# Two-layer modulated trunk: RWKV mixing, top-k sparse attention, gated FFNs

A Trainium2 kernel in Tile, and a series of changes to it. Each change is traced through the code, then its result is given.

The kernel runs two layers over 1024 tokens in two halves of 512: layer 0 mixes tokens with a chunked RWKV recurrence, layer 1 with top-k sparse attention, and each ends in a gated feed-forward part. Most projection weights arrive by DMA in "wst" tiles, are split into high and low float32r parts, and are multiplied on the Tensor engine as three products that accumulate in PSUM. The modulation vectors are computed in twelve groups of four columns per layer into `modf`, transposed by `ada_done` into the layer's DRAM tile in `modd`, and read back by `ln_tiles`. Python generators, advanced by `take` at fixed points of the projection loops, place much of this side work between the matmuls. Tiles of one tag share a fixed number of slots, and every read waits for the writes to the same bytes that the code issued earlier.

## The inputs

The reference program's inputs, by name, type and shape:

~~~text
x: float32 [1, 1024, 1024]
c: float32 [1, 1024]
ada_w: float32 [2, 1024, 6144]
ada_b: float32 [2, 6144]
ln_g: float32 [2, 2, 1024]
ln_b: float32 [2, 2, 1024]
ffn_w_in: float32 [2, 1024, 5632]
ffn_w_out: float32 [2, 2816, 1024]
rwkv_mu: float32 [1, 6, 1024]
rwkv_w_rkv: float32 [1, 3, 1024, 1024]
rwkv_w0: float32 [1, 1024]
rwkv_w1: float32 [1, 1024, 64]
rwkv_w2: float32 [1, 64, 1024]
rwkv_a0: float32 [1, 1024]
rwkv_a1: float32 [1, 1024, 64]
rwkv_a2: float32 [1, 64, 1024]
rwkv_v0: float32 [0, 1024]
rwkv_v1: float32 [0, 1024, 32]
rwkv_v2: float32 [0, 32, 1024]
rwkv_g1: float32 [1, 1024, 160]
rwkv_g2: float32 [1, 160, 1024]
rwkv_k_k: float32 [1, 1024]
rwkv_k_a: float32 [1, 1024]
rwkv_r_k: float32 [1, 16, 64]
rwkv_lnx_g: float32 [1, 1024]
rwkv_lnx_b: float32 [1, 1024]
rwkv_w_out: float32 [1, 1024, 1024]
dsa_w_in: float32 [1, 1024, 1736]
dsa_kv_norm: float32 [1, 128]
dsa_w_uk: float32 [1, 16, 64, 128]
dsa_w_uv: float32 [1, 16, 128, 64]
dsa_w_out: float32 [1, 1024, 1024]
rel_bias: float32 [32, 16]
~~~

## The kernel

This version passes the check below. Parts that the changes do not touch are left out, as marked.

~~~python
import math
from contextlib import ExitStack
import numpy as np
import concourse.bass as bass
import concourse.tile as tile
from concourse import mybir
from concourse._compat import with_exitstack
F32 = mybir.dt.float32
F32R = mybir.dt.float32r
BF16 = mybir.dt.bfloat16
I32 = mybir.dt.int32
I16 = mybir.dt.int16
AF = mybir.ActivationFunctionType
OP = mybir.AluOpType
AX = mybir.AxisListType
PSUM = bass.MemoryType.PSUM
P = 128
T = 1024
D = 1024
KT = D // P
HN = 512
NTT = HN // P
FH = 2816
FT = FH // P
LAG = 3
MH = 3
C0 = 9
RST = 4
GA = (1, 3, 5)
NH = 4
HPS = 4
KAPPA = math.exp(-0.5)
ALPHA = 4.0 ** 0.25
LN_EPS = 1e-5
GN_EPS = 64e-5
RMS_EPS = 1e-6
NEG = -1.0e30
LOWEST = -3.0e38
TOPK = 256
C_ID, C_CEN, C_M, C_M64, C_RST, C_CS, C_CN, C_BLK, C_E4 = 0, 128, 256, 512, 576, 640, 768, 896, 1024
C_ALL = 1025
def constants():
# ... lines 43 to 67 left out
    return a, oh
def dap(ap, off, dims):
    return bass.AP(tensor=ap.tensor, offset=ap.offset + off, ap=[list(d) for d in dims])
@with_exitstack
def trunk(ctx, tc, a, out):
    nc = tc.nc
    S = ctx.enter_context
    def pool(st, name, bufs=1, space=None, side=None):
        kw = {} if space is None else {"space": space}
        if side:
            kw["side"] = side
        return st.enter_context(tc.tile_pool(name=name, bufs=bufs, reuse_waits="tile", **kw))
    cp = pool(ctx, "const")
    wp = pool(ctx, "w")
    cur = []
    def banks(st, name, **bufs):
        cur.append((pool(st, name, space=PSUM), bufs))
        st.callback(cur.pop)
    def psx(tag):
        p, bufs = cur[-1]
        return p.tile([P, 512], F32, tag=tag, bufs=bufs[tag], name="ps" + tag)
# ... lines 89 to 91 left out
    V = nc.vector
    A = nc.scalar
    G = nc.gpsimd
    dma = nc.sync.dma_start
    dma2 = nc.gpsimd.dma_start
    def act(o, i, f=AF.Identity, **kw):
        return A.activation(o, i, f, **kw)
    lastv, lastg = [None], [None]
    def sub(eng, lo, x, hi):
        i = eng.tensor_tensor(lo, x, hi.bitcast(F32), op=OP.subtract)
        (lastv if eng is V else lastg)[0] = i
    def hilo(hi, lo, x, eng=G):
        V.tensor_scalar(hi, x, 1.0, None, op0=OP.mult)
        sub(eng, lo, x, hi)
    def gmul(o, x, y):
        G.tensor_tensor(o, x, y, op=OP.mult)
    cst = cp.tile([P, C_ALL], F32, name="cst")
# ... lines 109 to 111 left out
    vf = cp.tile([P, NV1 + NV2 + 48], F32, name="vf")
    modf = cp.tile([P, 2, 48], F32, name="modf")
    sa = ExitStack()
    banks(sa, "psA", t=2,u=1,g=3,l=2)
    csr = cp.tile([P, 8, 32], F32, name="csr")
    st0 = wp.tile([P, 1024], F32, tag="wst", bufs=3, name="wst")
# ... lines 118 to 120 left out
    dma(cst, a["cst"])
    act(s8, c8, AF.Silu)
    pt = psu()
    nc.tensor.transpose(pt[:, 0:8], s8, ident[:8, :8])
    V.tensor_copy(csr, pt[:, 0:8, None].to_broadcast([P, 8, 32]))
    def vec_loads():
        rows = lambda nm, off, k: dap(a[nm], off, [[P, k], [1, P]])
        yield dma(r1[0:48, :], rows("rwkv_mu", 0, 48))
        yield dma(r2[64:112, :], rows("ada_b", 0, 48))
# ... lines 130 to 153 left out
    ommu = cp.tile([P, 48], F32, name="ommu")
    omka = cp.tile([P, 8], F32, name="omka")
    ones = cp.tile([P, 1], F32, name="ones")
    V.memset(ones, 1.0)
    mhalf = cp.tile([P, 8], F32, name="mhalf")
    V.memset(mhalf, -0.5)
    gne = cp.tile([P, 1], F32, name="gne")
# ... lines 161 to 163 left out
    def wst():
        return wp.tile([P, 1024], F32, tag="wst", bufs=3, name="wst")
    def split(st, n=1024, step=512):
        hi, lo = [], []
        for c in range(0, n, step):
            m = min(step, n - c)
            h_ = wp.tile([P, 512], F32R, tag="whi", bufs=6, name="whi")
            l_ = wp.tile([P, 512], F32R, tag="wlo", bufs=6, name="wlo")
            A.copy(h_[:, :m], st[:, c:c + m])
            sub(low[0], l_[:, :m], st[:, c:c + m], h_[:, :m])
            low.append(low.pop(0))
            hi.append(h_)
            lo.append(l_)
        return hi, lo
    def wcols(w, off, ld, ncol=P):
        st = wst()
        dma(st[:, :KT * ncol].rearrange("p (k n) -> p k n", n=ncol), dap(w, off, [[ld, P], [P * ld, KT], [1, ncol]]))
        kp = 512 // ncol
        hi, lo = split(st, KT * ncol, kp * ncol)
        v = lambda t: [t[k // kp][:, k % kp * ncol:k % kp * ncol + ncol] for k in range(KT)]
        return v(hi), v(lo)
    def wrows(w, k0, nk, col, ld, perm=False):
        st = wst()
        st3 = st[:, :nk * 512].rearrange("p (k n) -> p k n", n=512)
        if perm:
            for b in range(2):
                dma(st3[64 * b:64 * b + 64], dap(w, (k0 + b) * P * ld + col, [[ld, 64], [64 * ld, 2], [1, 512]]))
        else:
            dma(st3, dap(w, k0 * P * ld + col, [[ld, P], [P * ld, nk], [1, 512]]))
        hi, lo = split(st, nk * 512)
        return hi, lo
    def mm3(o, lh, ll, rh, rl, first, last):
        mm(o, lh, rh, start=first, stop=False)
        mm(o, lh, rl, start=False, stop=False)
        mm(o, ll, rh, start=False, stop=last)
    bank = ["g"]
    def proj_fm(w, off, ld, xhi, xlo, ncol=P, c=slice(0, 512)):
        wh, wl = wcols(w, off, ld, ncol)
        o = psx(bank[0])
        for k in range(KT):
            mm3(o[:ncol, c], wh[k], wl[k], xhi[k][:, c], xlo[k][:, c], k == 0, k == KT - 1)
        return o
    modd = [tc.dram_tile([48, P], F32, name=f"modd{l}") for l in range(2)]
    def ada_mm(o, st, k0):
        for i, s_ in enumerate(st):
            k = k0 + i
            q = 32 * (k % 4)
            mm(o[q:q + 32, :], csr[:, k, :], s_, start=k < 4, stop=k >= 4, skip_group_check=True)
    def ada_out(l, j, o, tmp):
        pm = tmp()
        A.copy(pm, o)
        mp = pst()
        for i in range(4):
            mm(mp[:, i:i + 1], pm[:, i * P:(i + 1) * P], e4, start=i == 0, stop=True, skip_group_check=True)
        V.tensor_tensor(modf[:, l, j * 4:j * 4 + 4], mp[:, 0:4], adb[l][:, j * 4:j * 4 + 4], op=OP.add)
    def ada(l, j0, j1, stage, tmp):
        for j in range(j0, j1):
            o = psx("l")
            for k2 in range(4):
                st = stage()
                dma(st.rearrange("p (k n) -> p k n", n=512),
                    dap(a["ada_w"], l * D * 6 * D + 2 * k2 * P * 6 * D + j * 512, [[6 * D, P], [P * 6 * D, 2], [1, 512]]))
                ada_mm(o, (st[:, 0:512], st[:, 512:1024]), 2 * k2)
                if k2 < 3:
                    yield
            ada_out(l, j, o, tmp)
            yield
    def take(gen, n=1000):
        for _ in range(n):
            if next(gen, gen) is gen:
                return
    es = [slice(0, 64), slice(64, 128)]
    def weave(ga, na, gb, nb):
        ia = ib = 0
        while ga or gb:
            if ga and (not gb or ia * nb <= ib * na):
                ia += 1
                ga = None if next(ga, ga) is ga else ga
# ... lines 242 to 244 left out
    def ada_v(l, j, stage, tmp):
        acc = tmp()
        for k2 in range(4):
            st = stage()
            dma(st.rearrange("p (k n) -> p k n", n=512),
                dap(a["ada_w"], l * D * 6 * D + 2 * k2 * P * 6 * D + j * 512, [[6 * D, P], [P * 6 * D, 2], [1, 512]]))
            for i in range(2):
                k = 2 * k2 + i
                if k == 0:
                    V.tensor_scalar(acc, st[:, 0:512], csr[:, 0, 0:1], None, op0=OP.mult)
                else:
                    V.scalar_tensor_tensor(acc, st[:, i * 512:i * 512 + 512], csr[:, k, 0:1], acc, op0=OP.mult, op1=OP.add)
        mp = pst()
        for i in range(4):
            mm(mp[:, i:i + 1], acc[:, i * P:(i + 1) * P], ones, start=i == 0, stop=True, skip_group_check=True)
        V.tensor_tensor(modf[:, l, j * 4:j * 4 + 4], mp[:, 0:4], adb[l][:, j * 4:j * 4 + 4], op=OP.add)
    def ada_done(l, tmp, c0=0, c1=48):
        pt = pst()
        n = c1 - c0
        nc.tensor.transpose(pt[:n, :P], modf[:, l, c0:c1], ident)
        r = tmp()[:n, :P]
        V.tensor_copy(r, pt[:n, :P])
        dma(modd[l][c0:c1, :], r)
    hsc = cp.tile([P, 4, 8], F32, name="hsc")
    hbi = cp.tile([P, 4, 8], F32, name="hbi")
    def hin_vec(l, s):
        i = 2 * l + s
        sh = modf[:, l, 24 * s:24 * s + 8]
        sc = modf[:, l, 24 * s + 8:24 * s + 16]
        pl, p_s = (i - 1) // 2, (i - 1) % 2
        V.scalar_tensor_tensor(hsc[:, i, :], sc, 1.0, lng(pl, p_s), op0=OP.add, op1=OP.mult)
        V.scalar_tensor_tensor(hbi[:, i, :], sc, 1.0, lnb(pl, p_s), op0=OP.add, op1=OP.mult)
        V.tensor_tensor(hbi[:, i, :], hbi[:, i, :], sh, op=OP.add)
    BW = 384
    bsd = tc.dram_tile([16, P * (BW + 1)], F32, name="bsd")
    def bias_table(tile_):
        st, gr = wst(), tile_()[0:16, 0:BW]
        rb_, oh_ = st[0:32, 0:16], st[0:32, 128:512]
        dma(rb_, a["rel_bias"])
        dma(oh_, a["onehot"])
        o = pst()
        mm(o[:16, 0:BW], rb_, oh_, start=True, stop=True)
        V.tensor_copy(gr, o[:16, 0:BW])
        for q in range(0, P, 16):
            yield dma(bsd.rearrange("h (q i) -> h q i", i=BW + 1)[:, q:q + 16, 0:BW], gr[:, None, :].to_broadcast([16, 16, BW]))
# ... lines 290 to 298 left out
    def g2_order():
        for e in range(2):
            for b in range(2):
                dma(dap(g2d, e * P + b * 64, [[D, 160], [256, 4], [1, 64]]), dap(a["rwkv_g2"], e * 64 + b * P, [[D, 160], [256, 4], [1, 64]]))
    f1 = cp.tile([P, KT, 16], F32, name="f1")
    f2 = cp.tile([P, KT, 16], F32, name="f2")
    hcar = cp.tile([P, KT], F32, name="hcar")
    def ptile(p1, tag="tmp", bufs=7):
        return p1.tile([P, HN], F32, tag=tag, bufs=bufs, name=tag)
# ... lines 308 to 319 left out
    def rwkv_head(hf, p1, pr, res, xq=None):
        h = [p1.tile([P, 513], F32, tag="h", bufs=8, name="h") for _ in range(KT)]
# ... lines 322 to 326 left out
        lr = lambda: pr.tile([P, 1024], F32, tag="lr", bufs=2, name="lr")
# ... lines 328 to 332 left out
        gb_ = pr.tile([P, KT, 32], F32, tag="lr2", name="lr2")
# ... lines 334 to 381 left out
    def rwkv_proj(hf, p1, head, between, betweenv):
# ... lines 383 to 385 left out
        def mix2(m, hook=None):
            hi, lo = [], []
            for ft in range(KT):
# ... lines 389 to 391 left out
                hi.append(p1.tile([P, HN], F32R, tag="xs", bufs=20, name="xs"))
                lo.append(p1.tile([P, HN], F32R, tag="xs", bufs=20, name="xs"))
# ... lines 394 to 399 left out
        def low_rank_in():
            res = []
            for t, nm in ((tw, "rwkv_w2"), (ta, "rwkv_a2")):
                xs = [p1.tile([P, HN], F32R, tag="xs", bufs=20, name="xs") for _ in range(2)]
# ... lines 404 to 406 left out
                for c in range(0, D, 512):
                    h_ = wp.tile([P, 512], F32R, tag="whi", bufs=6, name="whi")
# ... lines 409 to 414 left out
        def low_rank_out(lw, la):
            def prod(xs, w, _, ft):
                o = psx("l")
                w_ = w[ft // 4][:, ft % 4 * P:ft % 4 * P + P]
                mm(o, w_, xs[0], start=True, stop=False)
                mm(o, w_, xs[1], start=False, stop=True)
                return o
            for ft in range(KT):
# ... lines 423 to 426 left out
                av.append(p1.tile([P, HN], F32, tag="ak", bufs=16, name="av"))
# ... lines 428 to 431 left out
                d = p1.tile([P, 8, 65], F32, tag="d", bufs=8, name="d")
# ... lines 433 to 435 left out
        def spill(arr, t):
            if arr in "bk":
                for e in range(2):
                    dma(bkd[hf][64 * e:64 * e + 64, spill.ft, "bk".index(arr) ^ e, :], t[64 * e:64 * e + 64, :])
            else:
                dma(vad[hf][:, "var".index(arr), spill.ft, :], t)
# ... lines 442 to 446 left out
        def k_act(fts):
# ... lines 448 to 451 left out
            with tc.issue_after(last.ins):
                for ft in fts:
                    act(rn[ft], rn[ft], AF.Exp, scale=-0.5)
                    em.append(p1.tile([P, 8, 65], F32, tag="em", bufs=2, name="em"))
                    act(em[ft], dd[ft], AF.Exp, scale=KAPPA)
                    sig[0] = act(dd[ft], dd[ft], AF.Exp, scale=-KAPPA)
        def k_rests(fts):
            k_act(fts)
            for ft in fts:
                k_rest(ft, em[ft])
# ... lines 462 to 489 left out
        for ft in range(KT):
            o = proj_fm(a["rwkv_w_rkv"], D * D + ft * P, D, xh, xl)
            kt.append(p1.tile([P, HN], F32, tag="ak", bufs=16, name="kt"))
# ... lines 493 to 530 left out
    def tinv_dve(hf, tp):
        for b in range(2):
            n_ = tp.tile([P, 32, 32], F32, tag="tn", name="tn")
            x_ = tp.tile([P, 32, 32], F32, tag="tx", name="tx")
            for c in range(8):
                dma2(n_[16 * c:16 * c + 16], dap(nsd[hf], b * (32 * HN + 32) + c * 64, [[64 * HN, 16], [HN, 32], [1, 32]]))
            V.memset(x_, 0.0)
            V.memset(x_.rearrange("p a b -> p (a b)")[:, 0:1024:33], 1.0)
            for s in range(31):
                m = 31 - s
                t_ = tp.tile([P, 256], F32, tag="tt", bufs=1, name="tt")
                tv = t_[:, :m * (s + 1)].rearrange("p (t j) -> p t j", j=s + 1)
                V.tensor_tensor(tv, n_[:, s + 1:32, s, None].to_broadcast([P, m, s + 1]),
                                x_[:, s, None, 0:s + 1].to_broadcast([P, m, s + 1]), op=OP.mult)
                V.tensor_tensor(x_[:, s + 1:32, 0:s + 1], x_[:, s + 1:32, 0:s + 1], tv, op=OP.add)
                yield
            if b == 0:
                dma2(t1d[hf], x_)
            xt = tp.tile([P, 32, 32], F32, tag="tn", name="tn")
            V.tensor_copy(xt, x_.rearrange("p t j -> p j t"))
            dma2(dap(tsd[hf], b * (32 * 64 + 32), [[4096, P], [64, 32], [1, 32]]), xt)
            yield
    def tinv_merge(hf, g, tp):
        n1, t1, t2 = (tp.tile([P, 8, 32], F32, tag=f"m{i}", name=f"m{i}") for i in range(3))
        qs = [slice(32 * q, 32 * q + 32) for q in range(4)]
        for q in range(4):
            uq = g * 32 + q * 8
            dma2(n1[qs[q]], dap(nsd[hf], (uq % 16 * 64 + 32) * HN + uq // 16 * 64, [[HN, 32], [64 * HN, 8], [1, 32]]))
            dma2(t1[qs[q]], dap(t1d[hf], uq * 1024, [[32, 32], [1024, 8], [1, 32]]))
            dma2(t2[qs[q]], dap(tsd[hf], uq * 4096 + 32 * 64 + 32, [[64, 32], [4096, 8], [1, 32]]))
        for lh in (n1, t1):
            r_ = tp.tile([P, 8, 32], F32, tag="mr", bufs=2, name="mr")
# ... lines 563 to 568 left out
        for q in range(4):
            dma2(dap(tsd[hf], (g * 32 + q * 8) * 4096 + 32, [[64, 32], [4096, 8], [1, 32]]), r_[qs[q]])
    sc0 = ExitStack()
    def load_bkar(hf, c, cbk, car):
        t = slice(c * 64, c * 64 + 64)
        fl = lambda v: v.rearrange("p a f t -> p (a f) t")
        dma(fl(cbk), fl(bkd[hf][:, :, :, t]))
        for e in range(2):
            dma(fl(car[64 * e:64 * e + 64, :, :, e, :]), fl(vad[hf][64 * e:64 * e + 64, 1:3, :, t]))
    with ExitStack() as st:
        tpA = pool(st, "tinvA", side="right")
        p1 = pool(st, "proj", side="right")
        heads = [[], []]
        xq = [[], []]
# ... lines 583 to 585 left out
        def first_chunk():
            sr.close()
            p = pool(sc0, "chunk0")
            c0.append((p.tile([P, KT, 2, 64], F32, name="ctbk0"), p.tile([P, 2, KT, 2, 64], F32, name="ctar0")))
            cbk, car = c0[0]
            G.memset(car[64:128, :, :, 0, :], 0.0)
            G.memset(car[0:64, :, :, 1, :], 0.0)
            load_bkar(0, 0, cbk, car)
        hg = [rwkv_head(hf, p1, pr, heads[hf], xq) for hf in range(2)]
        ti = [tinv_dve(hf, tpA) for hf in range(2)]
        tmp_ = lambda: ptile(p1)
        ad = ada(0, 4, 10, wst, tmp_)
        def betweenv(i):
            take(ti[1], 4)
            if i % 2:
                tinv_merge(0, i // 2, tpA)
        def between0(i):
            if i < 8:
                take(ad, 2)
            if 8 <= i < 16:
                take(hg[1], 1)
        def between1(i):
            if i == C0:
                first_chunk()
            if i < 8:
                take(ti[0], 9)
                take(ad, 1)
            elif i < 16:
                if i == 9:
                    g2_order()
                if i > 8:
                    take(ti[1], 9)
                if i == 15:
                    take(ad)
                    ada_done(0, tmp_, 0, 40)
                    hin_vec(0, 1)
            else:
                take(ti[1])
        n1, vl = [0], vec_loads()
        def first(src):
            n1[0] += 1
            t = ptile(p1, "ak", 16) if n1[0] <= 16 else p1.tile([P, HN], F32R, tag="xs", bufs=20, name="xs").bitcast(F32)
            dma(t, src)
            take(vl, 1)
            return t
        def ada_tiles(j):
            return [first(dap(a["ada_w"], k * P * 6 * D + j * 512, [[6 * D, P], [1, 512]])) for k in range(KT)]
        def x_tiles(q):
            xq[q] += [first(a["x"][0, tt * P:tt * P + P, q * 512:q * 512 + 512]) for tt in range(NTT)]
        def ada_first(js, ws):
            for j, w in zip(js, ws):
                o = psx("g")
                ada_mm(o, w, 0)
                ada_out(0, j, o, tmp_)
            c = slice(js[0] * 4, js[0] * 4 + 4)
            V.tensor_scalar(hsc[:, 0, c], modf[:, 0, js[1] * 4:js[1] * 4 + 4], 1.0, None, op0=OP.add)
            V.tensor_copy(hbi[:, 0, c], modf[:, 0, js[0] * 4:js[0] * 4 + 4])
        ws = [ada_tiles(0)]
        x_tiles(0)
        ws.append(ada_tiles(2))
        take(hg[0], 1)
        ws += [ada_tiles(1), ada_tiles(3)]
        x_tiles(1)
# ... lines 649 to 662 left out
    def ln_tiles(l, s, big):
        g = gbp.tile([P, D], F32, tag="G", name="G")
        dma(g, dap(modd[l], (24 * s + 16) * P, [[0, P], [1, D]]))
        if 2 * l + s == 0:
            return g, None, None
        i = 2 * l + s - 1
        lg, lb = big(), big()
        dma(lg, dap(a["ln_g"], i * D, [[0, P], [1, D]]))
        dma(lb, dap(a["ln_b"], i * D, [[0, P], [1, D]]))
        V.tensor_scalar(lg, lg, ALPHA, None, op0=OP.mult)
        V.tensor_scalar(lb, lb, ALPHA, None, op0=OP.mult)
        return g, lg, lb
    def resid(l, s, hf, tt, lnt, r=None):
        held = r is not None
        if not held:
            r = p2.tile([P, D], F32, tag="R", bufs=2, name="R") if l + s == 0 else rtile()
# ... lines 679 to 688 left out
    def evac_y(r, o, n, lnt, tp):
        t = tp()
        V.scalar_tensor_tensor(t, lnt[0][:, n * 512:n * 512 + 512], 1.0, o, op0=OP.add, op1=OP.mult)
        V.tensor_tensor(r[:, n * 512:n * 512 + 512], r[:, n * 512:n * 512 + 512], t, op=OP.add)
    def layernorm(l, s, hf, tt, r, tp, eng=V):
        st6 = tp.tile([P, 2, 6], F32, tag="st6", bufs=2, name="st6")
        for n in range(2):
            V.bn_stats(st6[:, n, :], r[:, n * 512:n * 512 + 512])
        mv = tp.tile([P, 4], F32, tag="mv", bufs=2, name="mv")
# ... lines 698 to 712 left out
    NK = [(n, k2) for n in range(2) for k2 in range(KT // 2)]
    def out_pair(w, l, s, hf, q, xh, xl, c, lnt, rr, tp, bk, perm=False, order=NK):
        c = [slice(c + i * P, c + i * P + P) for i in range(2)]
        o = {}
        for n, k2 in order:
# ... lines 718 to 725 left out
            if k2 == KT // 2 - 1:
                for i in range(2):
                    evac_y(rr[2 * q + i], o[n][i], n, lnt, lambda: tp.tile([P, 512], F32, tag="yt", bufs=2, name="yt"))
# ... lines 729 to 731 left out
    def hint():
        return hp.tile([P, HN], F32R, tag="hin", bufs=16, name="hin")
    def hf32():
        return hp.tile([P, HN], F32, tag="hf32", bufs=2, name="hf32")
    def big():
        return bp[0].tile([P, D], F32, tag="z4", bufs=8, name="z4")
    bp = []
    def rtile():
        return rz.tile([P, D], F32, tag="R", bufs=4, name="R")
    def hin_prep(i, hf, zt=None, hook=None):
# ... lines 742 to 747 left out
        for ft in range(KT):
# ... lines 749 to 753 left out
            t = hp.tile([P, HN], F32, tag="hf32", bufs=2, name="hf32")
# ... lines 755 to 760 left out
    def hin_pair(i, q, zt, hi, lo):
        for f0 in range(0, KT, 2):
# ... lines 763 to 766 left out
            for f in range(2):
                ft, c, o = f0 + f, slice(q * 256, q * 256 + 256), pt[:, f * 256:f * 256 + 256]
                t = hp.tile([P, HN], F32, tag="hf32", bufs=2, name="hf32")[:, 0:256]
# ... lines 770 to 776 left out
    if True:
        pc = pool(sc, "core")
        yq_tile = lambda: p2.tile([P, KT, 256], F32, tag="yq", bufs=2, name="yq")
        yqs = {0: yq_tile()}
        uv, ttp, ctv = [], [], []
        for i in range(2):
            uv.append(pc.tile([P, 2, KT, 64], F32, name=f"uv{i}"))
            ttp.append(pc.tile([P, KT, 2, 64], F32, name=f"ttp{i}"))
            ctv.append(pc.tile([P, KT, 64], F32, name=f"ctv{i}"))
            if i == 0:
                lz = [pc.tile([P, KT, 2, 64], F32, name="lz0")]
                first_g1 = [pc.tile([P, 2, P], F32, tag="g10", bufs=4, name="g1") for _ in range(4)]
                first_bk = [pc.tile([P, 4, 2, 64], F32, tag="bk0", bufs=2, name="bk") for _ in range(2)]
        s_cur = pc.tile([P, KT, 64], F32, tag="S", bufs=2, name="S")
        lz.append(pc.tile([P, KT, 2, 64], F32, name="lz1"))
        c0.append((pc.tile([P, KT, 2, 64], F32, name="ctbk1"), pc.tile([P, 2, KT, 2, 64], F32, name="ctar1")))
# ... lines 793 to 800 left out
        def load_chunk(hf, c):
            (cbk, cv, car), tt_ = ct[c % 2], ttp[c % 2]
            dma(cv, vad[hf][:, 0, :, c * 64:c * 64 + 64])
            if hf + c:
                load_bkar(hf, c, cbk, car)
            for e in range(2):
                for r, j in ((0, 0), (32, 32)):
                    last = dma(tt_[64 * e + r:64 * e + r + 32, :, e, j:],
                               dap(tsd[hf], (c * 16 + e) * 4096 + r * 64 + j, [[64, 32], [2 * 4096, KT], [1, 64 - j]]))
            return last
        def pre_chunk(hf, c):
            (cbk, cv, car), w_, l_ = ct[c % 2], uv[c % 2], lz[c % 2]
            for e in range(2):
                G.tensor_copy(l_[64 * e:64 * e + 64, :, e, :], car[64 * e:64 * e + 64, 0, :, e, :])
            g1 = []
            for p in range(0, KT, 2):
                o = psg().rearrange("p (i x e t) -> p i x e t", i=2, x=2, e=2)
                for i in range(2):
                    for e in range(2):
                        mm(o[:, i, :, e, :], cbk[:, p + i].rearrange("p a t -> p (a t)"), car[:, :, p + i, e, :], start=True, stop=True)
                g = first_g1.pop() if first_g1 else pc.tile([P, 2, P], F32, tag=f"g1{c % 2}", bufs=4, name="g1")
                for e in range(2):
                    r = slice(64 * (1 - e), 64 * (1 - e) + 64)
                    V.tensor_tensor(l_[r, p:p + 2, e, :], o[r, :, 0, e, :],
                                    cst[r, None, C_M + 64 * e:C_M + 64 * e + 64].to_broadcast([64, 2, 64]), op=OP.mult)
                V.tensor_tensor(g, o[:, :, 1].rearrange("p i e t -> p i (e t)"), mask_r, op=OP.mult)
                g1.append(g)
            bk = []
            for p in range(0, KT, 4):
                o = pst()
                for i in range(4):
                    nc.tensor.transpose(o[:, i * P:i * P + P], cbk[:, p + i].rearrange("p a t -> p (a t)"), ident)
                b = first_bk.pop() if first_bk else pc.tile([P, 4, 2, 64], F32, tag=f"bk{c % 2}", bufs=2, name="bk")
                A.copy(b.rearrange("p a e j -> p (a e j)"), o)
                bk.append(b)
            o = pst()
            for p in range(KT):
                for e in range(2):
                    r0 = 64 * (1 - e)
                    mm(o[r0:r0 + 64, p * 64:p * 64 + 64], cv[:, p, :], cst[:, C_CEN + 64 * e:C_CEN + 64 * e + 64],
                       start=True, stop=True)
            for e in range(2):
                r0 = 64 * (1 - e)
                A.copy(w_[r0:r0 + 64, e].rearrange("p a i -> p (a i)"), o[r0:r0 + 64, :])
            return g1, bk
        def chain_chunk(hf, c, g1, bk, yq, state):
# ... lines 847 to 854 left out
            zs = pc.tile([P, KT, 64], F32, tag=f"zs{c % 2}", bufs=1, name="zs")
# ... lines 856 to 863 left out
            if gc < 15:
# ... lines 865 to 868 left out
                s_new = pc.tile([P, KT, 64], F32, tag="S", bufs=2, name="S")
                fac = pc.tile([P, KT], F32, tag="fac", bufs=2, name="fac")
# ... lines 871 to 886 left out
        def norm(o, y3, yn=None):
            sq = p2.tile([P, KT, 64], F32, tag="sq", bufs=1, name="sq")
            act(sq.rearrange("p a i -> p (a i)"), o, AF.Square)
            rv = p2.tile([P, KT], F32, tag="rv", bufs=2, name="rv")
# ... lines 891 to 893 left out
            yn = yn or p2.tile([P, KT, 64], F32, tag="yn", bufs=1, name="yn")
# ... lines 895 to 899 left out
        def post_q(hf, q, yq, oh, ol):
            t0 = q * 256
            sg = p2.tile([P, 2, 256], F32, tag="sg", bufs=1, name="sg")
            dma(sg[:, 0, :], sgd[hf][0:128, t0:t0 + 256])
            dma(sg[0:96, 1, :], dap(sgd[hf], 128 * HN + t0, [[0, 3], [HN, 32], [1, 256]]))
            sh, sl = (p2.tile([P, 2, 256], F32R, tag=nm, bufs=1, name=nm) for nm in ("sgh", "sgl"))
# ... lines 906 to 915 left out
            for c in range(0, D, 512):
                h_ = wp.tile([P, 512], F32R, tag="whi", bufs=6, name="whi")
# ... lines 918 to 921 left out
            for ft in range(KT):
                if ft % 2 == 0:
                    bo = p2.tile([P, 2, 256], F32, tag="bo", bufs=3, name="bo")
# ... lines 925 to 929 left out
                r2 = p2.tile([P, 256], F32, tag="r2", bufs=2, name="r2")
                V.scalar_tensor_tensor(r2, yq[:, ft, :], lxg[:, ft:ft + 1], bo[:, ft % 2, :], op0=OP.mult, op1=OP.add)
                V.scalar_tensor_tensor(r2, r2, lxb[:, ft:ft + 1], o, op0=OP.add, op1=OP.mult)
                oh.append(p2.tile([P, 256], F32R, tag="oq", bufs=16, name="oq"))
                ol.append(p2.tile([P, 256], F32R, tag="oq", bufs=16, name="oq"))
# ... lines 935 to 938 left out
        def tail(hf, q, yq):
            oh, ol = [], []
            yield from post_q(hf, q, yq, oh, ol)
            if q == 0:
                lnt[hf] = ln_tiles(0, 0, None)
            rr = {2 * q + i: resid(0, 0, hf, 2 * q + i, lnt[hf]) for i in range(2)}
            yield from out_pair(a["rwkv_w_out"], 0, 0, hf, q, oh, ol, 0, lnt[hf], rr, p2, (otag[0] * 2, otag[0] * 2), True)
# ... lines 946 to 949 left out
        def back(n=1, keep=0):
            with tc.issue_after(gate[0].ins):
                for _ in range(n):
                    while len(bg) > keep and next(bg[0], bg) is bg:
                        bg.pop(0)
# ... lines 955 to 958 left out
        for gc in range(17):
# ... lines 960 to 966 left out
            if gc == 16:
                (o, y3), = prev
                yr = p2.tile([P, KT, 64], F32, tag="yn", bufs=1, name="yn")
# ... lines 970 to 973 left out
            if gc == 14:
                zt = [rtile() for _ in range(NTT)]
                for tt in range(NTT):
                    dma(zt[tt], zd[0][0][tt * P:tt * P + P, :])
            if gc and c % 4 == 0:
                q = gc // 4 - 1
                bg.append(tail(q // 2, q % 2, yqs[q]))
            if gc < 15:
                pre = pre_chunk((gc + 1) // 8, (gc + 1) % 8)
            if gc < 14:
                ld = load_chunk((gc + 2) // 8, (gc + 2) % 8)
                if gc == 1:
                    gate[0] = ld
            if 1 <= gc < 5:
                tinv_merge(1, gc - 1, pc)
# ... lines 989 to 996 left out
    def rest(gate):
        for _ in range(RST):
            if bg and next(bg[0], bg) is bg:
                bg.pop()
                s2.close()
                bp.append(pool(ctx, "big", side="right"))
    FG = ((0, 8), (8, 15), (15, 22))
    NPAIR = 5
    bt = []
    def ffn(l, hfs, zt, step=lambda gate: None, x=None, pairs=False):
        with ExitStack() as st:
            tp = pool(st, f"ffn{l}{hfs[0]}")
            yt = lambda: tp.tile([P, 512], F32, tag="yt", bufs=2, name="yt")
            win, wo = a["ffn_w_in"], a["ffn_w_out"]
            bi, bo_ = l * D * 2 * FH, l * FH * D
            def gate_up(j, c, h_, l_):
                og = proj_fm(win, bi + j * P, 2 * FH, *x, c=c)
                sl = tp.tile([P, HN], F32, tag="sl", bufs=2, name="sl")
                act(sl[:, c], og[:, c], AF.Silu)
                ou = proj_fm(win, bi + FH + j * P, 2 * FH, *x, c=c)
                V.tensor_tensor(sl[:, c], sl[:, c], ou[:, c], op=OP.mult)
                hilo(h_[:, c], l_[:, c], sl[:, c], V)
            for hf in hfs:
                for g, (j0, j1) in enumerate(FG):
                    hh, hl = [], []
                    hid = lambda: tp.tile([P, HN], F32R, tag="hid", bufs=16, name="hid")
                    if g == 0 and pairs:
                        for q in range(2):
                            if q:
                                hin_pair(2 * l + 1, q, zt, *x)
                            for j in range(NPAIR):
# ... lines 1028 to 1031 left out
                                step(hl[j])
                    after = lastg[0]
                    for j in range(j0 + len(hh), j1):
                        hh.append(hid())
# ... lines 1036 to 1038 left out
                        if l == 0 and hf == 0 and j in (4, 6):
                            ada_v(0, 8 + j // 2, big, yt)
                            if j == 6:
                                ada_done(0, yt, 40, 48)
                        if l == 0 and hf == 0 and j >= 8 and j % 2 == 0:
                            ada_v(1, j // 2 - 4, big, yt)
                        if l == 0 and hf == 1 and j < 10 and j % 2 == 0:
                            ada_v(1, 7 + j // 2, big, yt)
                        if l == 0 and hf == 1 and j == 10:
                            ada_done(1, yt)
                            hin_vec(1, 0)
                            hin_vec(1, 1)
                            bt.append(bias_table(hf32))
                        if l == 0 and hf == 1 and j >= 10:
                            take(bt[0], 1)
                    if g == 0:
                        lnt = ln_tiles(l, 1, big)
                        with tc.issue_after(after.ins) if pairs else ExitStack():
                            rr = [resid(l, 1, hf, tt, lnt, zt[tt] if hf == hfs[0] else None) for tt in range(NTT)]
                    if g == 2 and hf != hfs[-1]:
                        x = hin_prep(2 * l + 1, hf + 1)
                    for tt2, n in ([(None, 0), (None, 1)] if g < 2 or l == 0 else [(0, 0), (0, 1), (1, 0), (1, 1)]):
                        tts = range(NTT) if tt2 is None else range(2 * tt2, 2 * tt2 + 2)
                        o = quad() if tt2 is None else [psg(), psx("gx"[n])]
                        for k2 in range(0, j1 - j0, 2):
                            nk = min(2, j1 - j0 - k2)
                            wh, wl = wrows(wo, j0 + k2, nk, bo_ + n * 512, D)
                            step(wl[0])
                            for i_, tt in enumerate(tts):
                                for i in range(nk):
                                    k = k2 + i
                                    mm3(o[i_], hh[k][:, tt * P:tt * P + P], hl[k][:, tt * P:tt * P + P],
                                        wh[i], wl[i], k == 0, k == j1 - j0 - 1)
                        for i_, tt in enumerate(tts):
                            evac_y(rr[tt], o[i_], n, lnt, yt)
                        if tt2 is not None and n == 1:
                            if l == 1 and tt2 == 0:
                                fin.clear()
                                for nm in ("ln_g", "ln_b"):
                                    fin.append(big())
                                    dma(fin[-1], dap(a[nm], 3 * D, [[0, P], [1, D]]))
                            for tt in tts:
# ... lines 1081 to 1088 left out
    LDW = 1736
# ... lines 1090 to 1093 left out
    with kw:
        ak = pool(kw, "attkeep")
        ckvh = ak.tile([P, 8, P], F32R, name="ckvh")
        ckvl = ak.tile([P, 8, P], F32R, name="ckvl")
        ckh = ak.tile([P, T], F32R, name="ckh")
        ckl = ak.tile([P, T], F32R, name="ckl")
        msk = {}
        for b in range(2, 8):
            msk[b] = ak.tile([P, (b + 1) * P], F32, name=f"sc{b}")
        msk[0] = cst[:, C_CN:C_CN + P]
        msk[1] = ak.tile([P, 256], F32, name="mk1")
        V.memset(msk[1][:, 0:128], 0.0)
        V.tensor_copy(msk[1][:, 128:256], cst[:, C_CN:C_CN + P])
        EV = (9, 3)
        def dsa_proj(hf, tp, kih, kil, kvn, step):
            xh, xl = hin_prep(2, hf)
            dt = lambda: tp.tile([P, HN], F32, tag="dt", bufs=3, name="dt")
# ... lines 1111 to 1117 left out
            wt = tp.tile([P, HN], F32, tag="wt", name="wt")
# ... lines 1119 to 1122 left out
            wix = tp.tile([P, 32], F32, tag="wix", bufs=2, name="wix")
            V.tensor_copy(wix, pt[:, 0:32])
            qi = []
            for i in range(4):
                o = proj_fm(win, 1152 + i * P, LDW, xh, xl)
                h_ = tp.tile([P, HN], F32R, tag="qi", bufs=8, name="qi")
                l_ = tp.tile([P, HN], F32R, tag="qi", bufs=8, name="qi")
# ... lines 1130 to 1132 left out
            def latent():
# ... lines 1134 to 1139 left out
                st_ = tp.tile([P, 12], F32, tag="rms", bufs=2, name="rms")
                jk = tp.tile([P, P], F32, tag="jk", bufs=2, name="jk")
# ... lines 1142 to 1157 left out
            def query(ft):
                o = proj_fm(win, ft * P, LDW, xh, xl)
                t = dt()
                A.copy(t, o)
                dma(qd[hf][ft], t)
                step(t)
# ... lines 1164 to 1166 left out
            for b in range(hf * 4, hf * 4 + 4):
# ... lines 1168 to 1172 left out
                for h in range(8):
# ... lines 1174 to 1178 left out
                    for s0, s1 in zip(cut, cut[1:]):
                        o = psg()
                        mm3(o[:, :s1 - s0], qh, ql, kih[r0:r0 + 64, s0:s1], kil[r0:r0 + 64, s0:s1], True, True)
                        rl = tp.tile([P, 512], F32, tag="rl", bufs=3, name="rl")
# ... lines 1183 to 1195 left out
        def topk(hf):
            bl = [b for b in range(hf * 4, hf * 4 + 4) if b >= 2]
            n = len(bl)
            key, fl, cd, gi = (ak.tile([P, n], I32, tag=f"{nm}{hf}", name=nm) for nm in ("key", "fl", "cd", "gi"))
            ct_ = ak.tile([P, n], F32, tag=f"ct{hf}", name="ct_")
            cf, kf, gf = cd.bitcast(F32), fl.bitcast(F32), gi.bitcast(F32)
            jb = big().bitcast(BF16)
            yield
            k16 = []
            room = 0
            for b in bl:
                w = (b + 1) * P
                if room < w:
                    t, room = big().bitcast(I16), 2 * T
                k = t[:, 2 * T - room:2 * T - room + w]
                room -= w
                x = msk[b].bitcast(I32)
                i_ = big().bitcast(I32)[:, :w]
                V.tensor_scalar(i_, x, 31, 0x7fffffff, op0=OP.arith_shift_right, op1=OP.bitwise_and)
                V.tensor_tensor(i_, i_, x, op=OP.bitwise_xor)
                V.tensor_copy(k, i_.bitcast(I16)[:, 1::2])
                k16.append(k)
            def count(src):
                for i, b in enumerate(bl):
                    w = (b + 1) * P
                    V.tensor_scalar(jb[:, :w], src[i], cf[:, i:i + 1], 0.0, op0=OP.is_ge, op1=OP.add, accum_out=ct_[:, i:i + 1])
            th2 = ak.tile([P, n], F32, tag=f"th2{hf}", name="th2")
            nb = ak.tile([P, n], F32, tag=f"nb{hf}", name="nb")
            ja = big().bitcast(BF16)
            for i, b in enumerate(bl):
                V.memset(th2[:, i:i + 1], 2.0 * TOPK - (b + 1) * P - 0.5)
            V.memset(kf, 2.0 ** 15)
            V.memset(nb, 0.5)
            for bit in range(15, -1, -1):
                for i, b in enumerate(bl):
                    act(ja[:, :(b + 1) * P], k16[i], AF.Sign, bias=nb[:, i:i + 1], accum_out=ct_[:, i:i + 1])
                V.tensor_tensor(gf, ct_, th2, op=OP.is_ge)
                V.scalar_tensor_tensor(kf, gf, -2.0 ** bit, kf, op0=OP.mult, op1=OP.add)
                if bit:
                    V.tensor_scalar(nb, kf, 0.5 - 2.0 ** (bit - 1), None, op0=OP.add)
                yield
            V.tensor_scalar(kf, kf, -1.0, None, op0=OP.mult)
            V.tensor_copy(key, kf)
            V.tensor_scalar(key, key, 16, None, op0=OP.logical_shift_left)
            V.tensor_scalar(fl, key, 31, 0x7fffffff, op0=OP.arith_shift_right, op1=OP.bitwise_and)
            V.tensor_tensor(fl, fl, key, op=OP.bitwise_xor)
            V.tensor_scalar(cd, fl, 1 << 15, None, op0=OP.bitwise_xor)
            for bit in range(15, -1, -1):
                count([msk[b] for b in bl])
                V.tensor_scalar(gi, ct_, TOPK - 0.5, 2.0 ** bit, op0=OP.is_ge, op1=OP.mult)
                if bit:
                    V.scalar_tensor_tensor(cd, gi, 1 << (bit - 1), fl, op0=OP.bitwise_xor, op1=OP.bitwise_xor)
                V.tensor_tensor(fl, fl, gi, op=OP.bitwise_xor)
                yield
            for i, b in enumerate(bl):
                w = (b + 1) * P
                th = kf[:, i:i + 1]
                V.tensor_scalar(jb[:, :w], msk[b], th, 0.0, op0=OP.is_gt, op1=OP.add, accum_out=ct_[:, i:i + 1])
                V.tensor_scalar(ct_[:, i:i + 1], ct_[:, i:i + 1], -1.0, float(TOPK), op0=OP.mult, op1=OP.add)
                eq = big()
                V.tensor_scalar(eq[:, :w], msk[b], th, None, op0=OP.is_equal)
                V.tensor_tensor_scan(eq[:, :w], eq[:, :w], eq[:, :w], 0.0, op0=OP.add, op1=OP.max)
                V.tensor_scalar(eq[:, :w], eq[:, :w], ct_[:, i:i + 1], None, op0=OP.is_le)
                V.scalar_tensor_tensor(eq[:, :w], msk[b], th, eq[:, :w], op0=OP.is_equal, op1=OP.mult)
                V.scalar_tensor_tensor(msk[b], msk[b], th, eq[:, :w], op0=OP.is_gt, op1=OP.add)
                V.tensor_scalar(msk[b], msk[b], -1.0, -NEG, op0=OP.add, op1=OP.mult)
            yield
        def hook(gen, per=1, first=True):
            if first:
                next(gen)
            def step(gate):
                with tc.issue_after(lastv[0].ins):
                    take(gen, per)
            return step
        def attention(hf):
            with ExitStack() as st:
# ... lines 1272 to 1274 left out
                def load_q(p):
                    q = hf32()
                    dma(q, qd[hf][p])
                    qh = tp.tile([P, HN], F32R, tag="qh", bufs=2, name="qh") if p else hint()
                    ql = tp.tile([P, HN], F32R, tag="ql", bufs=2, name="ql") if p else hint()
                    hilo(qh, ql, q)
                    return qh, ql
                def recip(p, sm):
# ... lines 1283 to 1285 left out
                    rc = tp.tile([P, 256], F32, tag="mb", bufs=3, name="rc")[0:8, :P]
                    V.tensor_copy(rc, pt[:8, :P])
                    dma(rcd[hf][p], rc)
                    rb = tp.tile([P, 4, P], F32, tag="rb", name="rb")
# ... lines 1290 to 1292 left out
                def finish(p, rb, oT):
                    rbf = rb.rearrange("p a b -> p (a b)")
                    V.tensor_tensor(rbf, rbf, oT, op=OP.mult)
                    oh.append(hint())
                    ol.append(hint())
                    hilo(oh[p], ol[p], rbf, V if p >= KT - 2 else G)
                q_, end, cps = load_q(0), None, {}
                for p in range(KT):
                    qh, ql = q_
                    uk = tp.tile([P, P], F32, tag="uk", bufs=1, name="uk") if p else wst()[:, 0:P]
                    dma(uk, dap(a["dsa_w_uk"], p * P * P, [[P, P], [1, P]]))
                    if p:
                        ukh = tp.tile([P, P], F32R, tag="ukh", bufs=1, name="ukh")
                        ukl = tp.tile([P, P], F32R, tag="ukl", bufs=1, name="ukl")
# ... lines 1307 to 1310 left out
                    uvw = tp.tile([P, 2, 64], F32, tag="uvw", bufs=1, name="uvw")
                    dma(uvw, dap(a["dsa_w_uv"], 2 * p * P * 64, [[64, P], [P * 64, 2], [1, 64]]))
                    bias = tp.tile([P, 2, 256], F32, tag="bias", bufs=2, name="bias") if p else hf32().rearrange("p (a n) -> p a n", a=2)
                    dma(bias, dap(bsd, 2 * p * P * (BW + 1) + 127, [[BW, P], [P * (BW + 1), 2], [1, 256]]))
                    sm = tp.tile([P, 16], F32, tag="sm", bufs=2, name="sm")
                    ols = []
                    for e in range(2):
# ... lines 1318 to 1327 left out
                        lh = tp.tile([P, HN], F32R, tag="lh", bufs=2, name="lh")
                        ll = tp.tile([P, HN], F32R, tag="ll", bufs=2, name="ll")
# ... lines 1330 to 1332 left out
                        for bi in range(4):
# ... lines 1334 to 1337 left out
                            mb = tp.tile([P, 256], F32, tag="mb", bufs=3, name="mb")
                            G.tensor_tensor(mb[:, 256 - w:], msk[b][:, n - w:n], bias[:, e, 256 - w:], op=OP.add)
                            lg = big()
                            mx = tp.tile([P, 4], F32, tag="mx", bufs=8, name="mx")
# ... lines 1342 to 1359 left out
                        for s in range(nb[3]):
# ... lines 1361 to 1367 left out
                            ph = tp.tile([P, 512], F32R, tag="ph", bufs=5, name="ph")
                            pl = tp.tile([P, 512], F32R, tag="ph", bufs=5, name="pl")
# ... lines 1370 to 1379 left out
                        ols.append(tp.tile([P, HN], F32, tag="ols", bufs=2, name="ols"))
# ... lines 1381 to 1402 left out
        with ExitStack() as st:
            tp = pool(st, "dsaproj")
            kvn = tp.tile([P, P], F32, name="kvn")
            dma(kvn, dap(a["dsa_kv_norm"], 0, [[0, P], [1, P]]))
            kih = tp.tile([P, T], F32R, name="kih")
            kil = tp.tile([P, T], F32R, name="kil")
# ... lines 1409 to 1424 left out
_INS = ['x', 'c', 'ada_w', 'ada_b', 'ln_g', 'ln_b', 'ffn_w_in', 'ffn_w_out', 'rwkv_mu', 'rwkv_w_rkv', 'rwkv_w0', 'rwkv_w1',
        'rwkv_w2', 'rwkv_a0', 'rwkv_a1', 'rwkv_a2', 'rwkv_g1', 'rwkv_g2', 'rwkv_k_k', 'rwkv_k_a', 'rwkv_r_k', 'rwkv_lnx_g',
        'rwkv_lnx_b', 'rwkv_w_out', 'dsa_w_in', 'dsa_kv_norm', 'dsa_w_uk', 'dsa_w_uv', 'dsa_w_out', 'rel_bias']
def kernel(**inputs):
# ... lines 1429 to 1437 left out
    for name, v in arrays.items():
        named[f"in_{name}_dram"] = v
        args[name] = nc.dram_tensor(f"in_{name}_dram", v.shape, mybir.dt.from_np(v.dtype), kind="ExternalInput").ap()
    out = nc.dram_tensor("out_0_dram", (1, T, D), F32, kind="ExternalOutput").ap()
# ... lines 1442 to 1446 left out
~~~

## The check

Each version is built for the chip and then run in the instruction-level simulator with its race detector on. The run must end, and the outputs must be finite and agree with the reference within bounds. A version can fail by a data race (a PSUM bank conflict among them), a semaphore race, a deadlock, NaN or inf, wrong values, a read of memory that it has not written, or a refusal by the build. The simulator fills memory that was never written with NaN and refuses most reads of bytes that still belong to an earlier tile. Tile gives a tile its slot at its first write; tiles of one tag take their slots in the order in which the code first writes them, while other ready work may be reordered; a deadlock over slots is found when the kernel is built.

## Change 1, to the kernel above

~~~diff
--- before.py
+++ after.py
@@ -617,7 +617,7 @@
                     take(ti[1], 9)
                 if i == 15:
                     take(ad)
-                    ada_done(0, tmp_, 0, 40)
+                    ada_done(0, tmp_)
                     hin_vec(0, 1)
             else:
                 take(ti[1])
@@ -804,9 +804,7 @@
             if hf + c:
                 load_bkar(hf, c, cbk, car)
             for e in range(2):
-                for r, j in ((0, 0), (32, 32)):
-                    last = dma(tt_[64 * e + r:64 * e + r + 32, :, e, j:],
-                               dap(tsd[hf], (c * 16 + e) * 4096 + r * 64 + j, [[64, 32], [2 * 4096, KT], [1, 64 - j]]))
+                last = dma(tt_[64 * e:64 * e + 64, :, e, :], dap(tsd[hf], (c * 16 + e) * 4096, [[64, 64], [2 * 4096, KT], [1, 64]]))
             return last
         def pre_chunk(hf, c):
             (cbk, cv, car), w_, l_ = ct[c % 2], uv[c % 2], lz[c % 2]
~~~

The change makes the first `ada_done` for layer 0 store all 48 columns of `modf`, and makes `load_chunk` fetch each 64x64 matrix of `tsd` whole instead of in two parts. Two things are to be checked: whether `modf[:, 0, 40:48]` is written before that `ada_done` transposes it, and whether rows 32 to 63, columns 0 to 31 of each `tsd` matrix are written before `load_chunk` reads them.

`ada_out` writes four columns, `j * 4:j * 4 + 4`, per group. The tiles in `ws` are for groups 0, 2, 1 and 3, and `ad = ada(0, 4, 10, wst, tmp_)` covers groups 4 to 9, so `take(ad)` leaves columns 0 to 39 written. Groups 10 and 11 come from `ada_v(0, 8 + j // 2, big, yt)` in `ffn`, later in the code. `ada_done(0, tmp_)` now transposes 48 columns: the last 8 are NaN and become 8 of the 48 rows of `pt`, 1024 of 6144 elements, which `V.tensor_copy(r, pt[:n, :P])` reads. On a chip this alone would do no harm, because `ada_done(0, yt, 40, 48)` stores those rows again before `ln_tiles` reads them.

`tinv_dve` stores the two diagonal blocks of each `tsd` matrix and `tinv_merge` the top-right one. The new `load_chunk` also reads rows 32 to 63, columns 0 to 31, a second fault. It is met later: `load_chunk` fills "core" tiles made after the block that holds `between1`, and waits for the merge stores.

Verdict: it produces NaN or inf.

Result: the version produced NaN or inf.

~~~text
NonfiniteError: pst_5107 has 1024 nan elements, 16.666666666666664%
~~~

## Change 2, to the kernel above

~~~diff
--- before.py
+++ after.py
@@ -96,7 +96,7 @@
     dma2 = nc.gpsimd.dma_start
     def act(o, i, f=AF.Identity, **kw):
         return A.activation(o, i, f, **kw)
-    lastv, lastg = [None], [None]
+    lastv, lastg, lastw = [None], [None], [None]
     def sub(eng, lo, x, hi):
         i = eng.tensor_tensor(lo, x, hi.bitcast(F32), op=OP.subtract)
         (lastv if eng is V else lastg)[0] = i
@@ -177,7 +177,7 @@
         return hi, lo
     def wcols(w, off, ld, ncol=P):
         st = wst()
-        dma(st[:, :KT * ncol].rearrange("p (k n) -> p k n", n=ncol), dap(w, off, [[ld, P], [P * ld, KT], [1, ncol]]))
+        lastw[0] = dma(st[:, :KT * ncol].rearrange("p (k n) -> p k n", n=ncol), dap(w, off, [[ld, P], [P * ld, KT], [1, ncol]]))
         kp = 512 // ncol
         hi, lo = split(st, KT * ncol, kp * ncol)
         v = lambda t: [t[k // kp][:, k % kp * ncol:k % kp * ncol + ncol] for k in range(KT)]
@@ -254,6 +254,8 @@
                     V.tensor_scalar(acc, st[:, 0:512], csr[:, 0, 0:1], None, op0=OP.mult)
                 else:
                     V.scalar_tensor_tensor(acc, st[:, i * 512:i * 512 + 512], csr[:, k, 0:1], acc, op0=OP.mult, op1=OP.add)
+            if k2 < 3:
+                yield
         mp = pst()
         for i in range(4):
             mm(mp[:, i:i + 1], acc[:, i * P:(i + 1) * P], ones, start=i == 0, stop=True, skip_group_check=True)
@@ -1002,7 +1004,19 @@
                 bp.append(pool(ctx, "big", side="right"))
     FG = ((0, 8), (8, 15), (15, 22))
     NPAIR = 5
-    bt = []
+    def beside():
+        for j in (10, 11):
+            yield from ada_v(0, j, big, hf32)
+        ada_done(0, hf32, 40, 48)
+        for j in range(12):
+            yield from ada_v(1, j, big, hf32)
+        ada_done(1, hf32)
+        hin_vec(1, 0)
+        hin_vec(1, 1)
+        for _ in bias_table(hf32):
+            yield
+            yield
+    side = beside()
     def ffn(l, hfs, zt, step=lambda gate: None, x=None, pairs=False):
         with ExitStack() as st:
             tp = pool(st, f"ffn{l}{hfs[0]}")
@@ -1036,21 +1050,9 @@
                         hl.append(hid())
                         gate_up(j, slice(0, HN), hh[-1], hl[-1])
                         step(hl[-1])
-                        if l == 0 and hf == 0 and j in (4, 6):
-                            ada_v(0, 8 + j // 2, big, yt)
-                            if j == 6:
-                                ada_done(0, yt, 40, 48)
-                        if l == 0 and hf == 0 and j >= 8 and j % 2 == 0:
-                            ada_v(1, j // 2 - 4, big, yt)
-                        if l == 0 and hf == 1 and j < 10 and j % 2 == 0:
-                            ada_v(1, 7 + j // 2, big, yt)
-                        if l == 0 and hf == 1 and j == 10:
-                            ada_done(1, yt)
-                            hin_vec(1, 0)
-                            hin_vec(1, 1)
-                            bt.append(bias_table(hf32))
-                        if l == 0 and hf == 1 and j >= 10:
-                            take(bt[0], 1)
+                        if l == 0:
+                            with tc.issue_after(lastw[0].ins):
+                                take(side, 2 if (hf or j > 3) else 0)
                     if g == 0:
                         lnt = ln_tiles(l, 1, big)
                         with tc.issue_after(after.ins) if pairs else ExitStack():
~~~

The change turns `ada_v` into a generator and moves the remaining modulation work and `bias_table` into one generator, `side`, advanced two steps after most calls of `gate_up` in layer 0. Two things are to be checked: whether `ada_done(0, hf32, 40, 48)` is reached before `ln_tiles(0, 1, big)` reads `modd[0]`, and whether an `hf32` accumulator held across yields leaves `hin_prep` the slots it needs.

`ada_v` yields after `k2` 0, 1 and 2, then finishes within the next step. Step 4 ends `ada_v(0, 10)` and begins group 11; step 7 ends that and runs `ada_done(0, hf32, 40, 48)`. In the first group of half 0, a loop that includes `j` 4 as the removed `j in (4, 6)` needed, `j` 4 to 7 take two steps each: eight. The store of rows 40 to 47 thus precedes `ln_tiles(l, 1, big)` in the code, and the load of `g` waits for it.

"hf32" has two slots. `hin_prep` for half 1 follows `j` 21 of half 0, after 18 × 2 = 36 steps, which is 12 × 3: the accumulator of `ada_v(1, 9)` holds one slot. Slots come from a free pool, so the other serves the tiles `t` of `hin_prep` in turn; step 37 ends the accumulator.

The 14 calls yield 42 times and `bias_table` accounts for 16 more. Both halves give 36 + 44 = 80 steps, so `hin_vec(1, 1)` in step 43 and the last `bsd` store in step 57 are reached.

Verdict: it passes the check.

Result: the version passed the check.

## Change 3, on top of change 2

~~~diff
--- before.py
+++ after.py
@@ -260,6 +260,7 @@
         for i in range(4):
             mm(mp[:, i:i + 1], acc[:, i * P:(i + 1) * P], ones, start=i == 0, stop=True, skip_group_check=True)
         V.tensor_tensor(modf[:, l, j * 4:j * 4 + 4], mp[:, 0:4], adb[l][:, j * 4:j * 4 + 4], op=OP.add)
+        yield
     def ada_done(l, tmp, c0=0, c1=48):
         pt = pst()
         n = c1 - c0
~~~

The change adds a `yield` at the end of `ada_v`, so that each call takes one more step of `side`. Two things are to be checked: whether `ada_done(0, hf32, 40, 48)` is still reached in the steps taken before `ln_tiles(0, 1, big)` reads `modd[0]`, and whether the steps taken in both halves of layer 0 still carry `side` through `hin_vec(1, 1)` and `bias_table`.

In the version it starts from, `ada_v` yields three times and its last part runs on into the next call. The added `yield` makes four steps per call: steps 1 to 4 belong to `ada_v(0, 10)`, steps 5 to 8 to `ada_v(0, 11)`, and `ada_done(0, hf32, 40, 48)` runs in step 9. `take(side, 2 if (hf or j > 3) else 0)` gives two steps at `j` 4, 5, 6 and 7 of the first group of half 0, eight in all. `ln_tiles(l, 1, big)` comes next, and step 9 comes at `j` 8.

Its `dma(g, ...)` starts at row 24 + 16 = 40 of `modd[0]` and reads 1024 elements, rows 40 to 47, into each of 128 partitions. `ada_done(0, tmp_, 0, 40)` stored rows 0 to 39 only. The store of the other eight follows the read in the code, so the read does not wait for it and every element fetched is NaN.

The second place holds: 14 × 4 + 16 = 72 yields fit in 36 + 44 = 80 steps, with `hin_vec(1, 1)` in step 57.

Verdict: it produces NaN or inf.

Result: the version produced NaN or inf.

~~~text
NonfiniteError: modd0_85 has 131072 nan elements, 100%
~~~

## Change 4, on top of change 2

~~~diff
--- before.py
+++ after.py
@@ -1004,19 +1004,6 @@
                 bp.append(pool(ctx, "big", side="right"))
     FG = ((0, 8), (8, 15), (15, 22))
     NPAIR = 5
-    def beside():
-        for j in (10, 11):
-            yield from ada_v(0, j, big, hf32)
-        ada_done(0, hf32, 40, 48)
-        for j in range(12):
-            yield from ada_v(1, j, big, hf32)
-        ada_done(1, hf32)
-        hin_vec(1, 0)
-        hin_vec(1, 1)
-        for _ in bias_table(hf32):
-            yield
-            yield
-    side = beside()
     def ffn(l, hfs, zt, step=lambda gate: None, x=None, pairs=False):
         with ExitStack() as st:
             tp = pool(st, f"ffn{l}{hfs[0]}")
@@ -1050,9 +1037,14 @@
                         hl.append(hid())
                         gate_up(j, slice(0, HN), hh[-1], hl[-1])
                         step(hl[-1])
-                        if l == 0:
-                            with tc.issue_after(lastw[0].ins):
-                                take(side, 2 if (hf or j > 3) else 0)
+                        if l == 0 and hf == 0 and j >= 4 and j % 2 == 0:
+                            ada_v(1, j // 2 - 2, big, yt)
+                        if l == 0 and hf == 1 and j < 6 and j % 2 == 0:
+                            ada_v(1, 9 + j // 2, big, yt)
+                        if l == 0 and hf == 1 and j == 6:
+                            ada_done(1, yt)
+                            hin_vec(1, 0)
+                            hin_vec(1, 1)
                     if g == 0:
                         lnt = ln_tiles(l, 1, big)
                         with tc.issue_after(after.ins) if pairs else ExitStack():
@@ -1221,22 +1213,15 @@
                 for i, b in enumerate(bl):
                     w = (b + 1) * P
                     V.tensor_scalar(jb[:, :w], src[i], cf[:, i:i + 1], 0.0, op0=OP.is_ge, op1=OP.add, accum_out=ct_[:, i:i + 1])
-            th2 = ak.tile([P, n], F32, tag=f"th2{hf}", name="th2")
-            nb = ak.tile([P, n], F32, tag=f"nb{hf}", name="nb")
-            ja = big().bitcast(BF16)
-            for i, b in enumerate(bl):
-                V.memset(th2[:, i:i + 1], 2.0 * TOPK - (b + 1) * P - 0.5)
-            V.memset(kf, 2.0 ** 15)
-            V.memset(nb, 0.5)
+            V.memset(kf, -2.0 ** 15)
+            V.memset(cf, 0.0)
             for bit in range(15, -1, -1):
-                for i, b in enumerate(bl):
-                    act(ja[:, :(b + 1) * P], k16[i], AF.Sign, bias=nb[:, i:i + 1], accum_out=ct_[:, i:i + 1])
-                V.tensor_tensor(gf, ct_, th2, op=OP.is_ge)
-                V.scalar_tensor_tensor(kf, gf, -2.0 ** bit, kf, op0=OP.mult, op1=OP.add)
+                count(k16)
+                V.tensor_scalar(gf, ct_, TOPK - 0.5, 2.0 ** bit, op0=OP.is_ge, op1=OP.mult)
                 if bit:
-                    V.tensor_scalar(nb, kf, 0.5 - 2.0 ** (bit - 1), None, op0=OP.add)
+                    V.scalar_tensor_tensor(cf, gf, 2.0 ** (bit - 1), kf, op0=OP.add, op1=OP.add)
+                V.tensor_tensor(kf, kf, gf, op=OP.add)
                 yield
-            V.tensor_scalar(kf, kf, -1.0, None, op0=OP.mult)
             V.tensor_copy(key, kf)
             V.tensor_scalar(key, key, 16, None, op0=OP.logical_shift_left)
             V.tensor_scalar(fl, key, 31, 0x7fffffff, op0=OP.arith_shift_right, op1=OP.bitwise_and)
~~~

The change removes `beside`, calls `ada_v` and `ada_done` for layer 1 directly in `ffn`, and replaces the `AF.Sign` counts in `topk` by `count(k16)`. Two things are to be checked: whether the `ada_v(1, ...)` calls write all of `modf[:, 1, :]` before `ada_done(1, yt)`, and whether rows 40 to 47 of `modd[0]` and the table `bsd` are written before `ln_tiles` and `attention` read them.

`ada_v`, as in the version it starts from, contains `if k2 < 3:` and `yield`, so a call only builds a generator; its body runs under `next`. `ada_v(1, j // 2 - 2, big, yt)` names groups 0 to 8 at even `j` from 4 to 20, and `ada_v(1, 9 + j // 2, big, yt)` groups 9 to 11 at `j` 0, 2 and 4. All twelve are named before `j == 6`, but both lines drop the generator, so none reaches its write of `modf`. `ada_done(1, yt)` then transposes 128 × 48 words of `modf[:, 1, :]` that hold no data, and `hin_vec(1, 0)` and `hin_vec(1, 1)` read 32 of the same columns.

The removed `beside` held `ada_done(0, hf32, 40, 48)` and `bias_table(hf32)`, so rows 40 to 47 of `modd[0]` and `bsd` also go unwritten, a second fault. The `hin_vec` reads come first: they have no write of `modf[:, 1, :]` to wait for and write `hsc` and `hbi`, which need no slot, so they are ready early. The load of `g` takes its "G" slot after the tiles of `ln_tiles(0, 0, None)`.

Verdict: it reads memory that it has not written, or goes out of bounds.

Result: the version read memory that it had not written, or went out of bounds.

~~~text
RuntimeError: Attempt to read data for sbuf tensor modf_63 (id: 8) accessed memory that's uninitialized
~~~

## Change 5, to the kernel above

~~~diff
--- before.py
+++ after.py
@@ -1048,9 +1048,6 @@
                             ada_done(1, yt)
                             hin_vec(1, 0)
                             hin_vec(1, 1)
-                            bt.append(bias_table(hf32))
-                        if l == 0 and hf == 1 and j >= 10:
-                            take(bt[0], 1)
                     if g == 0:
                         lnt = ln_tiles(l, 1, big)
                         with tc.issue_after(after.ins) if pairs else ExitStack():
@@ -1219,22 +1216,15 @@
                 for i, b in enumerate(bl):
                     w = (b + 1) * P
                     V.tensor_scalar(jb[:, :w], src[i], cf[:, i:i + 1], 0.0, op0=OP.is_ge, op1=OP.add, accum_out=ct_[:, i:i + 1])
-            th2 = ak.tile([P, n], F32, tag=f"th2{hf}", name="th2")
-            nb = ak.tile([P, n], F32, tag=f"nb{hf}", name="nb")
-            ja = big().bitcast(BF16)
-            for i, b in enumerate(bl):
-                V.memset(th2[:, i:i + 1], 2.0 * TOPK - (b + 1) * P - 0.5)
-            V.memset(kf, 2.0 ** 15)
-            V.memset(nb, 0.5)
+            V.memset(kf, -2.0 ** 15)
+            V.memset(cf, 0.0)
             for bit in range(15, -1, -1):
-                for i, b in enumerate(bl):
-                    act(ja[:, :(b + 1) * P], k16[i], AF.Sign, bias=nb[:, i:i + 1], accum_out=ct_[:, i:i + 1])
-                V.tensor_tensor(gf, ct_, th2, op=OP.is_ge)
-                V.scalar_tensor_tensor(kf, gf, -2.0 ** bit, kf, op0=OP.mult, op1=OP.add)
+                count(k16)
+                V.tensor_scalar(gf, ct_, TOPK - 0.5, 2.0 ** bit, op0=OP.is_ge, op1=OP.mult)
                 if bit:
-                    V.tensor_scalar(nb, kf, 0.5 - 2.0 ** (bit - 1), None, op0=OP.add)
+                    V.scalar_tensor_tensor(cf, gf, 2.0 ** (bit - 1), kf, op0=OP.add, op1=OP.add)
+                V.tensor_tensor(kf, kf, gf, op=OP.add)
                 yield
-            V.tensor_scalar(kf, kf, -1.0, None, op0=OP.mult)
             V.tensor_copy(key, kf)
             V.tensor_scalar(key, key, 16, None, op0=OP.logical_shift_left)
             V.tensor_scalar(fl, key, 31, 0x7fffffff, op0=OP.arith_shift_right, op1=OP.bitwise_and)
~~~

The change removes the creation and stepping of `bias_table` from `ffn`, and moves the first sixteen counts of `topk` from `AF.Sign` activations to `count(k16)` on the Vector engine. Two things are to be checked: whether `bsd` is written before `attention` loads `bias` from it, and whether `kf` and `cf`, started at -2^15 and 0, lead the search to the same `key`.

`bias_table` fills `bsd`: its loop over `q` issues eight DMAs, one per step. It is a generator, so these DMAs are issued only when it is advanced. The diff deletes `bt.append(bias_table(hf32))`, which made it, and `take(bt[0], 1)`, which advanced it at `j` 10 to 21 of half 1. `bt` stays an empty list and the stores go with those lines. `attention` still runs `dma(bias, dap(bsd, 2 * p * P * (BW + 1) + 127, ...))`, and at `p` 0 this reads 128 × 2 × 256 = 65536 elements of DRAM that hold no data. All are NaN, and the first load of `bias` is where it breaks.

The search itself holds. With `kf` at -2^15 the candidate for bit 15 is -2^15 + 2^15 = 0, the start of `cf`. A count of at least 256 adds 2^bit to `kf`, and `cf` becomes the new `kf` plus 2^(bit-1). The old loop started from +2^15, subtracted the same powers and negated at the end, so `key` is equal.

Verdict: it produces NaN or inf.

Result: the version produced NaN or inf.

~~~text
NonfiniteError: bsd_89 has 65536 nan elements, 100%
~~~
